# A change to a kernel

A Trainium2 kernel in Tile. Each change is traced through the code before it is run; then its result is given, and at the end why.

## The inputs

From the reference program:

~~~python
D_MODEL = 1024
BATCH = 1
SEQ = 512
DEPTH = 1
CHUNK = 64
HGRN_WIDTH = D_MODEL // 2
CONV_WIDTH = D_MODEL - HGRN_WIDTH
HGRN_EXPAND = 128
HGRN_HEADS = HGRN_WIDTH // HGRN_EXPAND
HGRN_HEAD_V = HGRN_WIDTH // HGRN_HEADS
CONV_KERNEL = 31
IN_COLS = 4 * HGRN_WIDTH + 2 * CONV_WIDTH
N_EXPERTS = 16
N_EXPERT_GROUPS = 4
EXPERTS_PER_GROUP = N_EXPERTS // N_EXPERT_GROUPS
TOP_K = 2
D_EXPERT = D_MODEL // 2
ALPHA = (2 * DEPTH) ** 0.25
BETA = (8 * DEPTH) ** -0.25
EPS = 1e-5
kernel_name = "hybrid_hgrn2_conformer_conv_grouped_moe_deepnorm"
_first_inputs = setup_inputs
_narrow_inputs = setup_inputs
~~~

The reference program's inputs, by name, type and shape:

~~~text
x: float32 [1, 512, 1024]
c: float32 [1, 1024]
ada_w: float32 [1, 1024, 6144]
ada_b: float32 [1, 6144]
w_in: float32 [1, 1024, 3072]
b_in: float32 [1, 3072]
hgrn_lb: float32 [1, 512]
hgrn_norm_w: float32 [1, 128]
conv_w: float32 [1, 31, 512]
conv_b: float32 [1, 512]
conv_ln_g: float32 [1, 512]
conv_ln_b: float32 [1, 512]
w_out: float32 [1, 1024, 1024]
b_out: float32 [1, 1024]
ln1_g: float32 [1, 1024]
ln1_b: float32 [1, 1024]
router_w: float32 [1024, 16]
router_bias: float32 [16]
w_gate: float32 [1, 16, 1024, 512]
w_up: float32 [1, 16, 1024, 512]
w_down: float32 [1, 16, 512, 1024]
ln2_g: float32 [1, 1024]
ln2_b: float32 [1, 1024]
~~~

## The kernel

This version passes the check below. Parts that the changes do not touch are left out, as marked.

~~~python
import math
from contextlib import ExitStack
from types import SimpleNamespace
import concourse.bass as bass
import concourse.tile as tile
from concourse import mybir
F32 = mybir.dt.float32
F32R = mybir.dt.float32r
F16 = mybir.dt.float16
BF16 = mybir.dt.bfloat16
I32 = mybir.dt.int32
AF = mybir.ActivationFunctionType
OP = mybir.AluOpType
AX = mybir.AxisListType
ET = mybir.EngineType
PSUM = bass.MemoryType.PSUM
T = 512
D = 1024
# ... lines 19 to 21 left out
EPS = 1e-5
def bcast_rows(ap, n, parts=128):
    return bass.AP(tensor=ap.tensor, offset=ap.offset, ap=[[0, parts], [1, n]])
def router(nc, tc, K, work, psum, lg_ps):
# ... lines 26 to 48 left out
    v.tensor_reduce(gm, gs, axis=AX.X, op=OP.max)
    eq = work.tile([128, 4, 4], F32, name="eq")
    v.tensor_tensor(eq, gs, gm[:, :, None].to_broadcast([128, 4, 4]), op=OP.is_equal)
    v.tensor_tensor(eq, eq, K.gcode[:, None, :].to_broadcast([128, 4, 4]), op=OP.mult)
    v.tensor_reduce(gm, eq, axis=AX.X, op=OP.max)
    v.tensor_tensor(eq, eq, gm[:, :, None].to_broadcast([128, 4, 4]), op=OP.is_equal)
    v.tensor_tensor(sel, sel, eq.rearrange("p t g -> p (t g)")[:, :, None].to_broadcast([128, 16, 4]), op=OP.mult)
# ... lines 56 to 58 left out
    pc = psum.tile([128, 2, 64], F32, name="pc")
# ... lines 60 to 62 left out
    v.tensor_tensor(code, sel3, K.eidx[:, None, :].to_broadcast([128, 4, 16]), op=OP.mult)
    hi = work.tile([128, 4], F32, name="hi")
    v.tensor_reduce(hi, code, axis=AX.X, op=OP.max)
    sel1 = work.tile([128, 4, 16], F32, name="sel1")
    v.tensor_tensor(sel1, code, hi[:, :, None].to_broadcast([128, 4, 16]), op=OP.is_equal)
# ... lines 68 to 70 left out
    v.tensor_reduce(ws[:, 0, :], wv, axis=AX.X, op=OP.add)
    v.tensor_tensor(wv, sel1, sg, op=OP.mult)
    v.tensor_reduce(ws[:, 1, :], wv, axis=AX.X, op=OP.add)
# ... lines 74 to 76 left out
    v.tensor_tensor(ws[:, 0, :], ws[:, 0, :], ws[:, 1, :], op=OP.subtract)
# ... lines 78 to 86 left out
    v.tensor_tensor(K.cnt, cnt, K.ebase, op=OP.subtract)
# ... lines 88 to 92 left out
    v.tensor_reduce(slot[:, 0, :], ps_, axis=AX.X, op=OP.add)
    v.tensor_tensor(ps_, sel1, pos, op=OP.mult)
    v.tensor_reduce(slot[:, 1, :], ps_, axis=AX.X, op=OP.add)
    v.tensor_tensor(slot[:, 0, :], slot[:, 0, :], slot[:, 1, :], op=OP.subtract)
    v.tensor_copy(K.slot, slot)
    for n, iot, dst, nc_ in ((32, K.iota32, K.dst32, 256), (64, K.iota64, K.dst64, 128)):
# ... lines 99 to 101 left out
        col = work.tile([128, 2, 4], F32, name="col", bufs=2)
        v.tensor_scalar(loi, K.slot, n - 1, None, op0=OP.bitwise_and)
        v.tensor_copy(lo, loi)
        v.tensor_tensor(col, slot, lo, op=OP.subtract)
        pi = psum.tile([128, nc_], F32, name="pi")
        i = 0
        for k in range(2):
            for t in range(4):
                oh = work.tile([128, 128], F16, name="oh", bufs=3)
                v.tensor_scalar(oh, iot, lo[:, k, t:t + 1], None, op0=OP.is_equal)
                rh = work.tile([128, nc_], F16, name=f"rh{n}", bufs=3)
                v.tensor_scalar(rh, K.iotac[:, 0:256:n // 32], col[:, k, t:t + 1], K.tokc[:, k, t:t + 1],
                                op0=OP.is_equal, op1=OP.mult)
                nc.tensor.matmul(pi, oh, rh, start=i == 0, stop=i == 7)
# ... lines 116 to 119 left out
        if n == 32:
            v.scalar_tensor_tensor(dst, pi, K.qm4, pad, op0=OP.add, op1=OP.add)
            v.tensor_scalar(K.idx, dst, 2047, None, op0=OP.bitwise_and)
        else:
            half = work.tile([128, nc_], F32, name="half")
            v.tensor_scalar(half, pi, 0.5, K.hm2, op0=OP.mult, op1=OP.add)
            v.tensor_tensor(dst, half, pad, op=OP.add)
def ident_const(nc, K, C, W):
    v, g = nc.vector, nc.gpsimd
    io = W.tile([128, 128], I32, name="io")
    g.iota(io, pattern=[[1, 128]], base=0, channel_multiplier=-1)
    K.ident = C.tile([128, 128], F32, name="ident")
    v.tensor_scalar(K.ident, io, 0.0, None, op0=OP.is_equal)
    K.rexp = C.tile([128, 4], F32, name="rexp")
    v.memset(K.rexp, -0.5)
def moe_consts(nc, K, C, W):
    v, g = nc.vector, nc.gpsimd
    io = W.tile([128, 128], I32, name="io")
    g.iota(io, pattern=[[1, 128]], base=0, channel_multiplier=-1)
    K.tri = C.tile([128, 128], BF16, name="tri")
    v.tensor_scalar(K.tri, io, 0.0, None, op0=OP.is_gt)
    K.onesb = C.tile([128, 128], BF16, name="onesb")
    v.memset(K.onesb, 1.0)
    io2 = W.tile([128, 256], I32, name="io2")
    g.iota(io2, pattern=[[32, 256]], base=0, channel_multiplier=0)
    K.iota256 = C.tile([128, 256], F16, name="iota256")
    v.tensor_copy(K.iota256, io2)
    K.iotac = K.iota256
    io6 = W.tile([128, 2, 64], I32, name="io6")
    g.iota(io6, pattern=[[0, 2], [1, 64]], base=0, channel_multiplier=0)
    K.iota64 = C.tile([128, 128], F16, name="iota64")
    v.tensor_copy(K.iota64, io6.rearrange("p a b -> p (a b)"))
    io3 = W.tile([128, 4, 32], I32, name="io3")
    g.iota(io3, pattern=[[0, 4], [1, 32]], base=0, channel_multiplier=0)
    K.iota32 = C.tile([128, 128], F16, name="iota32")
    v.tensor_copy(K.iota32, io3.rearrange("p a b -> p (a b)"))
    io4 = W.tile([128, 2, 4], I32, name="io4")
    g.iota(io4, pattern=[[2048, 2], [512, 4]], base=4, channel_multiplier=4)
    K.tokc = C.tile([128, 2, 4], F32, name="tokc")
    v.tensor_copy(K.tokc, io4)
    io5 = W.tile([128, 1], I32, name="io5")
    g.iota(io5, pattern=[[0, 1]], base=0, channel_multiplier=1)
    K.qm4 = C.tile([128, 1], F32, name="qm4")
    K.hm2 = C.tile([128, 1], F32, name="hm2")
    K.pad32 = C.tile([128, 1], F32, name="pad32")
    K.pad64 = C.tile([128, 1], F32, name="pad64")
# ... lines 166 to 170 left out
    v.tensor_scalar(K.pad32, K.pad32, K.qm4, 4096.0, op0=OP.subtract, op1=OP.add)
    v.tensor_scalar(K.pad64, K.pad64, K.hm2, 2048.0, op0=OP.subtract, op1=OP.add)
    K.gcode = C.tile([128, 4], F32, name="gcode")
    K.rank0 = C.tile([128, 16, 4], F32, name="rank0")
    K.eidx = C.tile([128, 16], F32, name="eidx")
    K.ebase = C.tile([128, 16], F32, name="ebase")
# ... lines 177 to 182 left out
    K.rbias = C.tile([128, 16], F32, name="rbias")
    K.wk = C.tile([128, 2, 4], F32, name="wk")
    K.slot = C.tile([128, 2, 4], I32, name="slot_i")
    K.cnt = C.tile([128, 16], I32, name="cnt_i")
def moe_tables(K, C):
    K.idx = C.tile([128, 256], I32, name="idx_i")
    K.dst32 = C.tile([128, 256], I32, name="dst32")
    K.dst64 = C.tile([128, 128], I32, name="dst64")
    K.g2q = C.tile([128, 256], F32, name="g2q")
    K.g2h = C.tile([128, 512], F32, name="g2h")
def moe_loads(nc, K, wp, w_gate, w_up, w_down):
    def load(e):
        gu, dn = [], []
        for k in range(8):
# ... lines 197 to 199 left out
            gu.append(w)
        for f in range(4):
            w = wp.tile([128, 1024], F32, name="wt")
            nc.sync.dma_start(w, w_down[e, f * 128:(f + 1) * 128, :])
            dn.append(w)
        return gu, dn
    return load
def moe(nc, tc, K, work, psum, wload, wpre, u2d, ysd):
    v, g, s, pe = nc.vector, nc.gpsimd, nc.scalar, nc.tensor
    u2q = u2d.rearrange("t (q c) -> (t q) c", q=4)
    W = dict(wpre)
    XE = [work.tile([128, 256], F32, name=f"xe{i}", bufs=1) for i in range(4)]
    HB = [work.tile([128, 256], F32, name=f"hb{i}", bufs=1) for i in range(4)]
    def gather(e, b):
        xg = work.tile([128, 256], F32, name="xg", bufs=6) if b < 2 else XE[b % 4]
        c = e * 16 + b
        g.indirect_dma_start(out=xg, out_offset=None, in_=u2q,
                             in_offset=bass.IndirectOffsetOnAxis(ap=K.idx[:, c:c + 1], axis=0))
        return xg
    def gu(e, b, xgs, hb):
# ... lines 220 to 223 left out
        pt = psum.tile([128, 2, 4, m], F32, name="pt", bufs=2)
        for i, xg in enumerate(xgs):
            for c in range(2):
                pe.transpose(pt[:, c, :, 32 * i:32 * i + 32], xg[:, c * 128:(c + 1) * 128], K.ident)
        xT = work.tile([128, 2, 4, m], F32, name="xT", bufs=2)
        v.tensor_copy(xT, pt)
        pg = psum.tile([128, 2, cw], F32, name="pg", bufs=2)
# ... lines 231 to 236 left out
        sl = work.tile([128, cw], F32, name="sl", bufs=2)
        s.activation(sl, pg[:, 0, :], AF.Silu)
        h = HB[hb][:, :cw]
        v.tensor_tensor(h, pg[:, 1, :], sl, op=OP.mult)
        return e, b, n, hb
    def dn(e, b, n, hb):
# ... lines 243 to 246 left out
        ph = psum.tile([128, n, 128], F32, name="ph", bufs=2)
        for c in range(n):
            pe.transpose(ph[:, c, :], h[:, c * 128:(c + 1) * 128], K.ident)
        hT = work.tile([128, n, 128], F32, name="hT", bufs=2)
        v.tensor_copy(hT, ph)
        dw = 1024 // nt
        po = psum.tile([128, dw], F32, name="po", bufs=2)
        wd = W[e][1]
        for f in range(4):
            j, c = divmod(f, n)
            for q in range(nt):
                pe.matmul(po[m * q:m * q + m, :], hT[:, c, j * m:j * m + m], wd[f][:, dw * q:dw * q + dw],
                          start=f == 0, stop=f == 3)
        o = work.tile([128, dw], F32, name="o", bufs=2)
        v.tensor_tensor(o, po, K.g2q if n == 1 else K.g2h, op=OP.mult)
        dst, c = (K.dst32, e * 16 + b) if n == 1 else (K.dst64, e * 8 + b // 2)
        g.indirect_dma_start(out=ysd.rearrange("r (q c) -> (r q) c", c=dw),
                             out_offset=bass.IndirectOffsetOnAxis(ap=dst[:, c:c + 1], axis=0), in_=o, in_offset=None)
    engines = (ET.PE, ET.Activation, ET.DVE, ET.Pool)
    def extras(e, first, second):
        n_e = nc.values_load(K.cnt[0:1, e:e + 1], engines=engines, min_val=0, max_val=512)
        def level(b, prev, xgs):
            hb = next(i for i in (0, 1) if i != prev[3])
# ... lines 270 to 276 left out
            if nx is None:
# ... lines 278 to 299 left out
def layer_stats(nc, K, work, z, n, tag):
    v = nc.vector
    st = work.tile([128, n // 512, 6], F32, name=tag + "st", bufs=2)
    for i in range(n // 512):
        v.bn_stats(st[:, i, :], z[:, i * 512:(i + 1) * 512])
    mv = work.tile([128, 3], F32, name=tag + "mv", bufs=2)
    v.bn_aggr(mv[:, 0:2], st.rearrange("p a b -> p (a b)"))
    v.tensor_scalar(mv[:, 1:2], mv[:, 1:2], EPS, None, op0=OP.add)
    nc.gpsimd.tensor_tensor(mv[:, 2:3], mv[:, 1:2], K.rexp[:, 0:1], op=OP.pow)
    return mv[:, 0:1], mv[:, 2:3]
def tail(nc, tc, K, work, ysd, out):
    v, g = nc.vector, nc.gpsimd
    rows = []
    for k in range(2):
        for t in range(4):
            r = work.tile([128, 1024], F32, name=f"r{k}", bufs=2)
            nc.sync.dma_start(r, ysd[k * 512 + t * 128:k * 512 + (t + 1) * 128, :])
            rows.append(r)
    for t in range(4):
        z = K.x1a[:, t, :]
        v.scalar_tensor_tensor(z, rows[t], K.wk[:, 0, t:t + 1], z, op0=OP.mult, op1=OP.add)
    for t in range(4):
        z = K.x1a[:, t, :]
        v.scalar_tensor_tensor(z, rows[4 + t], K.wk[:, 1, t:t + 1], z, op0=OP.mult, op1=OP.add)
        mean, rstd = layer_stats(nc, K, work, z, 1024, "f")
        y = work.tile([128, 1024], F32, name="yo", bufs=2)
        v.scalar_tensor_tensor(y, z, mean, K.ln2g, op0=OP.subtract, op1=OP.mult)
        v.scalar_tensor_tensor(y, y, rstd, K.ln2b, op0=OP.mult, op1=OP.add)
        nc.sync.dma_start(out[t * 128:(t + 1) * 128, :], y)
NCH = 8
Q4 = 11
# ... lines 331 to 345 stand in the diff
    cw = W.tile([31, 512], F32, name="cw")
    nc.gpsimd.dma_start(cw, I["conv_w"][0])
# ... lines 348 to 358 stand in the diff
    v.tensor_copy(K.convw.rearrange("p m j -> p (m j)"), pw[:, :124])
    K.nbf = C.tile([128, 4], F32, name="nbf")
    v.tensor_scalar(K.nbf, K.cols[:, 4:8], -1.0, None, op0=OP.mult)
class Views:
    def __init__(self, alloc):
        self.alloc = alloc
    def tile(self, shape, dt, name):
        n = math.prod(shape[1:])
        t = self.alloc()[:shape[0], :n]
        if dt != F32:
            t = t.bitcast(dt)
        if len(shape) == 3:
            t = t.rearrange("p (a b) -> p a b", a=shape[1])
        return t
# ... lines 373 to 382 stand in the diff
        return A.tile([128, 512], F32, name="t2", bufs=T2)
    def q4():
        return A.tile([128, 1024], F32, name="q4", bufs=Q4)
# ... lines 386 to 391 stand in the diff
    CV = Views(lambda: A.tile([128, 512], F32, name="cv", bufs=4))
    crow = V.tile([8, 128], F32, "crow")
    s.dma_start(crow, I["c"].rearrange("o (r c) -> (o r) c", c=128))
    X = K.X
    U = A.tile([128, 16, 512], F32R, name="U")
    ab = I["ada_b"]
    x_t = I["x"].rearrange("(t p) d -> t p d", p=128)
    xns = []
    for t in range(4):
        xt = q4()
        nc.sync.dma_start(xt, x_t[t])
        xns.append(xt)
    def ada_load(part, i, ring):
        k, c0 = i // 2, part * 2048 + (i % 2) * 1024
        w = ring()
        nc.sync.dma_start(w, I["ada_w"][k * 128:(k + 1) * 128, c0:c0 + 1024])
        return w
    def ada_mul(pa, i, w):
        for jj in range(2):
            j = (i % 2) * 2 + jj
            pe.matmul(pa[32 * j:32 * j + 32, :], condr[:, i // 2, :], w[:, jj * 512:(jj + 1) * 512],
                      start=i < 2, stop=i >= 14)
    def ada_bias(part, b_):
        g.dma_start(b_, bass.AP(tensor=ab.tensor, offset=ab.offset + part * 2048, ap=[[512, 4], [0, 32], [1, 512]]))
        return b_
    early = [ada_load(0, i, q4 if i < 7 else w4) for i in range(11)]
    ident_const(nc, K, K.C, V)
    pc = ms()
    pe.transpose(pc[:, :8], crow, K.ident[:8, :8])
    cond = A.tile([128, 8], F32, name="cond")
    s.activation(cond, pc[:, :8], AF.Sigmoid)
    v.tensor_tensor(cond, cond, pc[:, :8], op=OP.mult)
    condr = A.tile([128, 8, 32], F32, name="condr")
    v.tensor_copy(condr, cond[:, :, None].to_broadcast([128, 8, 32]))
    rows, cw = load_smalls(nc, K, CV, I)
    bias1 = ada_bias(0, A.tile([128, 512], F32, name="cv", bufs=4))
    pa = ms()
    for i in range(4):
        ada_mul(pa, i, early[i])
    st = [layer_stats(nc, K, A, xns[0], 1024, "x")]
    for t in range(4):
        if t < 3:
            st.append(layer_stats(nc, K, A, xns[t + 1], 1024, "x"))
        mean, rstd = st[t]
        v.tensor_scalar(xns[t], xns[t], mean, rstd, op0=OP.subtract, op1=OP.mult)
    for k in range(8):
        p = pj()
        for t in range(4):
            pe.transpose(p[:, t * 128:(t + 1) * 128], xns[t][:, k * 128:(k + 1) * 128], K.ident)
        s.activation(X[:, k, :], p, AF.Copy)
        if k < 7:
            ada_mul(pa, 4 + k, early[4 + k])
    for i in range(11, 16):
        early.append(ada_load(0, i, q4 if i < 15 else w4))
    turn_smalls(nc, K, K.C, psum, rows, cw)
    moe_consts(nc, K, K.C, V)
    mix_consts(nc, K, K.C, V)
    for i in range(11, 16):
        ada_mul(pa, i, early[i])
    mrow = t2()
    v.tensor_tensor(mrow, pa, bias1, op=OP.add)
    pm = ms()
    for c in range(4):
        pe.transpose(pm[:, c * 128:(c + 1) * 128], mrow[:, c * 128:(c + 1) * 128], K.ident)
    mcol = A.tile([128, 4, 4], F32, name="mcol")
    v.tensor_copy(mcol, pm.rearrange("p (c j r) -> p c j r", c=4, j=4)[:, :, :, 0])
    v.tensor_scalar(mcol[:, :, 2:4], mcol[:, :, 2:4], 1.0, None, op0=OP.add)
    def modulated(k):
        sh, sc = mcol[:, k % 4, k // 4:k // 4 + 1], mcol[:, k % 4, 2 + k // 4:3 + k // 4]
        s.activation(U[:, k, :], X[:, k, :], AF.Identity, bias=sh, scale=sc)
        v.tensor_scalar(X[:, k, :], X[:, k, :], sc, sh, op0=OP.mult, op1=OP.add)
        v.tensor_tensor(U[:, 8 + k, :], X[:, k, :], U[:, k, :].bitcast(F32), op=OP.subtract)
    w_in, w_out = I["w_in"], I["w_out"]
    srcs = [w_in[st * 256:(st + 1) * 256, gi * 512:(gi + 1) * 512] for gi in (4, 5, 1, 0, 2, 3) for st in range(4)]
    srcs += [w_out[st * 256:(st + 1) * 256, n * 512:(n + 1) * 512] for n in range(2) for st in range(4)]
    raws, parts = {}, {}
    ahead = [26]
    def fetch(i):
        if i < ahead[0] and i not in raws:
            raws[i] = w4().rearrange("p (k n) -> p k n", k=2)
            nc.sync.dma_start(raws[i], srcs[i].rearrange("(k p) n -> p k n", p=128))
    def split(i, eng=None):
        if i < len(srcs) and i not in parts:
            fetch(i)
            if i == 31:
                H, L = (A.tile([128, 1024], F32, name="w4", bufs=W4).bitcast(F32R).rearrange("p (k n) -> p k n", k=2)
                        for _ in range(2))
            else:
                H = A.tile([128, 2, 512], F32R, name="wH", bufs=WB)
                L = A.tile([128, 2, 512], F32R, name="wL", bufs=WB)
            s.activation(H, raws[i], AF.Copy)
            (eng or g).tensor_tensor(L, raws[i], H.bitcast(F32), op=OP.subtract)
            parts[i] = H, L
    def step(i, out, channel_major):
# ... lines 486 to 495 stand in the diff
                    prods = ((U[:, k, sl], H[:, kk, :]), (U[:, k, sl], L[:, kk, :]), (U[:, 8 + k, sl], H[:, kk, :]))
# ... lines 497 to 513 stand in the diff
    split(0)
    modulated(0)
    modulated(1)
    split(1)
    for k in range(2, 8):
        modulated(k)
    ap_ = A.tile([128, 4, 542], F32, name="apad")
    g.memset(ap_[:, :, 0:30], 0.0)
    ca = []
    for m, p in enumerate(project(0, True)):
        t_ = A.tile([128, 512], F32, name="cv", bufs=4)
        s.activation(t_, p, AF.Identity, bias=col(K, "b_in", 16 + m))
        ca.append(t_)
    for m, p in enumerate(project(1, True)):
        sgm = t2()
# ... lines 529 to 535 stand in the diff
    part = [A.tile([128, 512], F32, name="cpart", bufs=4) for _ in range(4)]
    nd = 31 - NACT
    def conv_act(m, j):
        def f():
            pr = part[m] if j == nd else t2()
# ... lines 541 to 546 stand in the diff
            w = K.convw[:, m, j:j + 1]
            if j == 0:
                v.tensor_scalar(acc[m], ap_[:, m, 0:512], w, col(K, "conv_b", m), op0=OP.mult, op1=OP.add)
# ... lines 550 to 579 stand in the diff
        v.scalar_tensor_tensor(q_[h], pq[h], col(K, "b_in", h), sgm, op0=OP.add, op1=OP.mult)
    dec = A.tile([128, 4, NCH], F32, name="dec")
    ext = A.tile([128, 4, 2, NCH], F32, name="ext")
    def decays(h):
        b = bs[h]
        bf = b.rearrange("p c i -> p (c i)")
        nc.sync.dma_start(spill[0, h], bf)
        nc.sync.dma_start(spill[1, h], q_[h])
        nc.sync.dma_start(spill[2, h], kk_[h])
# ... lines 589 to 626 stand in the diff
                          for x in (p, q_[h], SC[h], K.cmask4))
        for t in range(4):
            sl = slice(t * 128, (t + 1) * 128)
            pe.matmul(p5[:, t, :, 1, :], kk_[h][:, sl], q5[:, t, :, 1, :], start=True, stop=True)
            for c in range(2):
                r = t * 128 + c * 64
                pe.matmul(p[64 * c:64 * c + 32, r:r + 32], kk_[h][:, r:r + 32], q_[h][:, r:r + 32], start=True, stop=True)
        for c in range(2):
            v.copy_predicated(m5[:, :, c, 1, :], c5[:, :, c, 1, :], p5[:, :, c, 1, :])
# ... lines 636 to 687 stand in the diff
                      skip_group_check=True)
            for i in range(2):
                c = 2 * t + i
# ... lines 691 to 706 stand in the diff
                                   so[t][:, h * 128:(h + 1) * 128], op0=OP.mult, op1=OP.mult)
        return ha
    def turn(h, ha):
# ... lines 710 to 777 stand in the diff
        ga, be = col(K, "conv_ln_g", m), col(K, "conv_ln_b", m)
# ... lines 779 to 785 stand in the diff
    nc.sync.dma_start(xz, I["x"].rearrange("(t p) d -> p t d", p=128))
    bc = {}
    for nm, src in (("bo", I["b_out"]), ("g1", modd[0:2, :]), ("sh2", modd[2:4, :]), ("sc2", modd[4:6, :]),
# ... lines 789 to 842 stand in the diff
        sl = slice(t * 128, (t + 1) * 128)
        for k in range(8):
            H, L = parts[28 + k // 2]
# ... lines 846 to 851 stand in the diff
            norm2(t - 1)
        if t >= 2:
            logits(t - 2)
    norm2(3)
    logits(2)
    logits(3)
def general(nc, tc, K, A, ms, bad, spill, SC, t2):
    v, g, s, pe = nc.vector, nc.gpsimd, nc.scalar, nc.tensor
    flag = nc.values_load(bad[0:1, 0:1], engines=(ET.PE, ET.Activation, ET.DVE, ET.Pool), min_val=0, max_val=1)
    with tc.If(flag > 0):
        for h in range(4):
            v.memset(SC[h], 0.0)
        for h in range(4):
            bqk = []
            for i in range(3):
                t_ = t2()
                g.dma_start(t_, spill[i, h])
                bqk.append(t_)
            b, q, k = bqk
            for lv in range(7):
                x_ = t2()
                if lv:
# ... lines 874 to 876 left out
                    mid = bv[:, :, 0, n - 1:n].to_broadcast([128, nb, n])
                    v.tensor_tensor(xv[:, :, 1, :], bv[:, :, 1, :], mid, op=OP.subtract)
                    v.tensor_tensor(xv[:, :, 0, :], mid, bv[:, :, 0, :], op=OP.subtract)
                    s.activation(x_, x_, AF.Exp)
                    v.tensor_tensor(xv[:, :, 1, :], xv[:, :, 1, :], qv[:, :, 1, :], op=OP.mult)
                    v.tensor_tensor(xv[:, :, 0, :], xv[:, :, 0, :], kv[:, :, 0, :], op=OP.mult)
                    left = right = x_
                else:
                    left, right = k, q
                p = ms()
                for t in range(4):
                    sl = slice(t * 128, (t + 1) * 128)
                    pe.matmul(p[:, sl], left[:, sl], right[:, sl], start=True, stop=True)
                v.copy_predicated(SC[h].rearrange("p (t j) -> p t j", t=4), K.lmask[:, lv, None, :].to_broadcast([128, 4, 128]),
                                  p.rearrange("p (t j) -> p t j", t=4))
# ... lines 892 to 898 stand in the diff
    v.memset(K.smask.rearrange("p (c i) -> p c i", i=64)[:, :, 0:1], 0.0)
    st = W.tile([128, 3, 128], I32, name="st")
    g.iota(st[:, 0, :], pattern=[[0, 128]], base=0, channel_multiplier=1)
    g.iota(st[:, 1, :], pattern=[[1, 128]], base=0, channel_multiplier=0)
    v.tensor_tensor(st[:, 2, :], st[:, 0, :], st[:, 1, :], op=OP.bitwise_xor)
    lt = W.tile([128, 128], F32, name="lt")
    v.tensor_tensor(lt, st[:, 0, :], st[:, 1, :], op=OP.is_lt)
    K.lmask = C.tile([128, 7, 128], mybir.dt.uint8, name="lmask")
    K.cmask = W.tile([128, 128], F32, name="cmask")
    sh = W.tile([128, 128], I32, name="sh")
    v.tensor_scalar(K.lmask[:, 0, :], st[:, 2, :], 0.0, None, op0=OP.is_equal)
    v.tensor_copy(K.cmask, K.lmask[:, 0, :])
    for lv in range(1, 7):
        v.tensor_scalar(sh, st[:, 2, :], lv - 1, None, op0=OP.logical_shift_right)
        v.scalar_tensor_tensor(K.lmask[:, lv, :], sh, 1.0, lt, op0=OP.is_equal, op1=OP.mult)
        v.tensor_tensor(K.cmask, K.cmask, K.lmask[:, lv, :], op=OP.max)
    K.cmask4 = C.tile([128, 512], mybir.dt.uint8, name="cmask4")
    v.tensor_copy(K.cmask4.rearrange("p (t j) -> p t j", t=4), K.cmask[:, None, :].to_broadcast([128, 4, 128]))
def hybrid(tc, ctx, I, out):
    nc = tc.nc
    K = SimpleNamespace()
    modd = nc.dram_tensor("modd", (8, 512), F32, kind="Internal").ap()
    spill = nc.dram_tensor("spill", (3, 4, 128, 512), F32, kind="Internal").ap()
    u2d = nc.dram_tensor("u2d", (T, D), F32, kind="Internal").ap()
    ysd = nc.dram_tensor("ysd", (2 * T + 64, D), F32, kind="Internal").ap()
    C = ctx.enter_context(tc.tile_pool(name="C", bufs=1))
    K.C = C
    K.X = C.tile([128, 8, 512], F32, name="X")
    with tc.tile_pool(name="ps", bufs=1, space=PSUM) as ps:
        with tc.tile_pool(name="A", bufs=1) as A, tc.manual_schedule():
            mixer(nc, tc, K, I, ps, A, modd, spill, u2d)
    K.x1a = K.X.rearrange("p (t a) n -> p t (a n)", t=4)
    with tc.tile_pool(name="tb", bufs=1) as tb, tc.tile_pool(name="wp", bufs=36) as wp:
        moe_tables(K, tb)
        nc.gpsimd.dma_start(K.g2q, bass.AP(tensor=modd.tensor, offset=modd.offset + 6 * 512, ap=[[256, 4], [0, 32], [1, 256]]))
        nc.gpsimd.dma_start(K.g2h, bass.AP(tensor=modd.tensor, offset=modd.offset + 6 * 512, ap=[[512, 2], [0, 64], [1, 512]]))
        load = moe_loads(nc, K, wp, I["w_gate"][0], I["w_up"][0], I["w_down"][0])
        pre = {0: load(0), 1: load(1)}
        with tc.tile_pool(name="rp", bufs=1, space=PSUM) as rp, tc.tile_pool(name="rw", bufs=1) as rw:
            router(nc, tc, K, rw, rp, [K.lg[:, t, :] for t in range(4)])
        with tc.tile_pool(name="mp", bufs=1, space=PSUM) as mp, tc.tile_pool(name="mw", bufs=1) as mw:
            moe(nc, tc, K, mw, mp, load, pre, u2d, ysd)
    with tc.tile_pool(name="tw", bufs=1) as tw:
        K.ln2g = tw.tile([128, D], F32, name="ln2g")
        K.ln2b = tw.tile([128, D], F32, name="ln2b")
        nc.scalar.dma_start(K.ln2g, bcast_rows(I["ln2_g"], D))
        nc.scalar.dma_start(K.ln2b, bcast_rows(I["ln2_b"], D))
        tail(nc, tc, K, tw, ysd, out)
_INS = ["x", "c", "ada_w", "ada_b", "w_in", "b_in", "hgrn_norm_w", "conv_w", "conv_b", "conv_ln_g", "conv_ln_b",
        "w_out", "b_out", "ln1_g", "ln1_b", "router_w", "router_bias", "w_gate", "w_up", "w_down", "ln2_g", "ln2_b"]
def kernel(**inputs):
    import numpy as _np
    import concourse.bacc as _bacc
    from concourse.bass_utils import run_bass_kernel_spmd as _run
    nc = _bacc.Bacc("TRN2", target_bir_lowering=False, num_devices=1)
    arrays, I = {}, {}
    for name in _INS:
        a = _np.ascontiguousarray(inputs[name])
        arrays[f"in_{name}_dram"] = a
        I[name] = nc.dram_tensor(f"in_{name}_dram", a.shape, mybir.dt.from_np(a.dtype), kind="ExternalInput").ap()
    for name in ("x", "ada_w", "w_in", "w_out"):
        I[name] = I[name][0]
    out = nc.dram_tensor("out_0_dram", (1, T, D), F32, kind="ExternalOutput").ap()
    with tile.TileContext(nc) as tc:
        with ExitStack() as ctx:
            hybrid(tc, ctx, I, out[0])
    r = _run(nc, [arrays], core_ids=[0])
    return r.results[0]["out_0_dram"]
~~~

## The check

Each version is built for the chip and then run in the instruction-level simulator with its race detector on. The run must end, and the outputs must be finite and agree with the reference within bounds. A version can fail by a data race, a semaphore race, a deadlock, NaN or inf, wrong values, a read of memory that it has not written, or a refusal by the build. The simulator fills memory that was never written with NaN and refuses most reads of bytes that still belong to an earlier tile. Tile gives a tile its slot at its first write; tiles of one tag take their slots in the order in which the code first writes them, while other ready work may be reordered; a deadlock over slots is found when the kernel is built.

## Change 1, to the kernel above

~~~diff
--- before.py
+++ after.py
@@ -331,15 +331,14 @@
 T2 = 8
 W4 = 4
 WB = 3
-NACT = 8
-SB = 4
+NACT = 9
 LIM = 80.0
 def load_smalls(nc, K, W, I):
     rows = W.tile([128, 128], F32, name="rows")
     nc.vector.memset(rows, 0.0)
     r = 0
     K.c0 = {}
-    for nm, n in (("b_in", 24), ("conv_b", 4), ("conv_ln_g", 4), ("conv_ln_b", 4)):
+    for nm, n in (("b_in", 24), ("conv_b", 4), ("conv_ln_g", 4), ("conv_ln_b", 4), ("hgrn_norm_w", 1)):
         nc.gpsimd.dma_start(rows[r:r + n, :], I[nm].rearrange("o (r c) -> (o r) c", c=128))
         K.c0[nm] = r
         r += n
@@ -348,11 +347,11 @@
     return rows, cw
 def turn_smalls(nc, K, C, psum, rows, cw):
     v = nc.vector
-    pt = psum.tile([128, 512], F32, name="ms", bufs=4)
+    pt = psum.tile([128, 512], F32, name="ms", bufs=3)
     nc.tensor.transpose(pt[:, :128], rows, K.ident)
     K.cols = C.tile([128, 64], F32, name="cols")
     v.tensor_copy(K.cols, pt[:, :64])
-    pw = psum.tile([128, 512], F32, name="ms", bufs=4)
+    pw = psum.tile([128, 512], F32, name="ms", bufs=3)
     for m in range(4):
         nc.tensor.transpose(pw[:, m * 31:(m + 1) * 31], cw[:, m * 128:(m + 1) * 128], K.ident[:31, :31])
     K.convw = C.tile([128, 4, 31], F32, name="convw")
@@ -373,10 +372,23 @@
 def col(K, nm, i):
     c = K.c0[nm] + i
     return K.cols[:, c:c + 1]
+class Load:
+    def __init__(self, eng, base, per):
+        self.eng, self.base, self.per, self.at = eng, base, per, 0.0
+    def __getattr__(self, name):
+        f = getattr(self.eng, name)
+        def call(out, *a, **k):
+            n = math.prod(out.shape[1:])
+            self.at += 1.0 if "dma" in name else self.base + self.per * n
+            return f(out, *a, **k)
+        return call
 def mixer(nc, tc, K, I, psum, A, modd, spill, u2d):
-    v, g, s, pe = nc.vector, nc.gpsimd, nc.scalar, nc.tensor
+    v, g, s = Load(nc.vector, 0.1, 0.001), Load(nc.gpsimd, 0.1, 0.0022), Load(nc.scalar, 0.2, 0.0008)
+    pe = Load(nc.tensor, 0.0, 0.00042)
     def ms():
-        return psum.tile([128, 512], F32, name="ms", bufs=4)
+        return psum.tile([128, 512], F32, name="ms", bufs=3)
+    def pa_():
+        return psum.tile([128, 512], F32, name="pa", bufs=1)
     def pj():
         return psum.tile([128, 512], F32, name="pj", bufs=4)
     def t2():
@@ -386,6 +398,8 @@
     def q4pair():
         a = [q4() for _ in range(2)]
         return [a[i // 2][:, (i % 2) * 512:(i % 2 + 1) * 512] for i in range(4)]
+    def bb():
+        return A.tile([128, 512], F32, name="bb", bufs=4)
     def w4():
         return A.tile([128, 1024], F32, name="w4", bufs=W4)
     V = Views(t2)
@@ -486,10 +500,10 @@
         split(i + 2)
         fetch(i + 4)
         H, L = parts[i]
-        for kk in range(2):
-            k = (i % 4) * 2 + kk
-            for m in range(4):
-                sl = slice(m * 128, (m + 1) * 128)
+        for m in range(4):
+            sl = slice(m * 128, (m + 1) * 128)
+            for kk in range(2):
+                k = (i % 4) * 2 + kk
                 if channel_major:
                     prods = ((H[:, kk, sl], U[:, k, :]), (H[:, kk, sl], U[:, 8 + k, :]), (L[:, kk, sl], U[:, k, :]))
                 else:
@@ -497,17 +511,20 @@
                 for j, (x, y) in enumerate(prods):
                     pe.matmul(out[m], x, y, start=k == 0 and j == 0, stop=k == 7 and j == 2)
     dve, act = [], []
-    def fill(nd, na):
-        for q, n in ((dve, nd), (act, na)):
-            for _ in range(min(n, len(q))):
-                q.pop(0)()
-    def project(gi, channel_major, between=None, nd=0, na=0):
+    def fill(all_=False):
+        for e in (v, s, g):
+            e.at = max(e.at, pe.at - 8.0)
+        while dve and (all_ or v.at < pe.at):
+            dve.pop(0)()
+        while act and (all_ or (s.at < pe.at and g.at < pe.at)):
+            act.pop(0)()
+    def project(gi, channel_major, between=None):
         out = [pj() for _ in range(4)]
         for st in range(4):
             step(gi * 4 + st, out, channel_major)
             if between:
                 between(st)
-            fill(nd, na)
+            fill()
         return out
     for i in range(4):
         fetch(i)
@@ -529,7 +546,6 @@
         s.activation(sgm, p, AF.Sigmoid, bias=col(K, "b_in", 20 + m))
         v.tensor_tensor(ap_[:, m, 30:542], ca[m], sgm, op=OP.mult)
     b = I["b_in"]
-    g.dma_start(K.nw, bcast_rows(I["hgrn_norm_w"], 128))
     g.dma_start(K.bvo, bass.AP(tensor=b.tensor, offset=b.offset + 1024, ap=[[0, 128], [512, 2], [1, 512]]))
     g.dma_start(K.rbias, bcast_rows(I["router_bias"], 16))
     acc = [A.tile([128, 512], F32, name="cv", bufs=4) for _ in range(4)]
@@ -541,6 +557,7 @@
             s.activation(pr, ap_[:, m, j:j + 512], AF.Copy, scale=K.convw[:, m, j:j + 1])
             if j > nd:
                 g.tensor_tensor(part[m], part[m], pr, op=OP.add)
+        f.m = m
         return f
     def conv_dve(m, j):
         def f():
@@ -550,30 +567,39 @@
             else:
                 v.scalar_tensor_tensor(acc[m], ap_[:, m, j:j + 512], w, acc[m], op0=OP.mult, op1=OP.add)
         return f
+    def conv_sum(m):
+        def f():
+            while act and act[0].m <= m:
+                act.pop(0)()
+            v.tensor_tensor(acc[m], acc[m], part[m], op=OP.add)
+        return f
     for m in range(4):
-        dve += [conv_dve(m, j) for j in range(nd)]
+        dve += [conv_dve(m, j) for j in range(nd)] + [conv_sum(m)]
         act += [conv_act(m, j) for j in range(nd, 31)]
     kk_ = q4pair()
     q_ = q4pair()
     bs = []
-    pf = project(2, True, nd=6, na=2)
+    pf = project(2, True)
+    fa = []
     for h in range(4):
         s.activation(kk_[h], pf[h], AF.Sigmoid, bias=K.nbf[:, h:h + 1], scale=-1.0)
-    fa = []
-    for h in range(4):
         a_ = t2()
         s.activation(a_, pf[h], AF.Abs, bias=col(K, "b_in", 4 + h))
-        f_ = A.tile([128, NCH, 64], F32, name="bb", bufs=4).rearrange("p c i -> p (c i)")
+        f_ = bb()
         v.tensor_scalar(f_, pf[h], col(K, "b_in", 4 + h), 0.0, op0=OP.add, op1=OP.min)
         fa.append((a_, f_))
     def logs(h):
-        a_, f_ = fa[h]
-        s.activation(a_, a_, AF.Exp, scale=-1.0)
-        s.activation(a_, a_, AF.Ln, bias=1.0)
-        v.tensor_tensor(a_, f_, a_, op=OP.subtract)
-        v.tensor_tensor_scan(f_, K.smask, a_, 0.0, op0=OP.mult, op1=OP.add)
-        bs.append(f_.rearrange("p (c i) -> p c i", c=NCH))
-    pq = project(3, True, between=logs, nd=5, na=2)
+        if h:
+            return
+        for a_, f_ in fa:
+            s.activation(a_, a_, AF.Exp, scale=-1.0)
+        for a_, f_ in fa:
+            s.activation(a_, a_, AF.Ln, bias=1.0)
+        for a_, f_ in fa:
+            v.tensor_tensor(a_, f_, a_, op=OP.subtract)
+            v.tensor_tensor_scan(f_, K.smask, a_, 0.0, op0=OP.mult, op1=OP.add)
+            bs.append(f_.rearrange("p (c i) -> p c i", c=NCH))
+    pq = project(3, True, between=logs)
     for h in range(4):
         sgm = t2()
         s.activation(sgm, pq[h], AF.Sigmoid, bias=col(K, "b_in", h))
@@ -589,38 +615,63 @@
         df = t2()
         d = df.rearrange("p (c i) -> p c i", c=NCH)
         v.tensor_tensor(d, b, b[:, :, 31:32].to_broadcast([128, NCH, 64]), op=OP.subtract)
+        e2f = t2()
+        v.tensor_tensor(e2f.rearrange("p (c i) -> p c i", c=NCH), b[:, :, 63:64].to_broadcast([128, NCH, 64]), b,
+                        op=OP.subtract)
         v.tensor_copy(ext[:, h, 0, :], d[:, :, 0])
         v.tensor_scalar(ext[:, h, 1, :], d[:, :, 63], -1.0, None, op0=OP.mult)
-        ef = t2()
-        s.activation(ef, bf, AF.Exp)
         e3 = t2()
         s.activation(e3, df, AF.Exp)
         s.activation(df, df, AF.Exp, scale=-1.0)
-        e2f = t2()
-        v.tensor_tensor(e2f.rearrange("p (c i) -> p c i", c=NCH), b[:, :, 63:64].to_broadcast([128, NCH, 64]), b,
-                        op=OP.subtract)
         s.activation(e2f, e2f, AF.Exp)
+        ef = t2()
+        s.activation(ef, bf, AF.Exp)
         g.tensor_tensor(X[:, h, :], q_[h], ef, op=OP.mult)
+        g.tensor_tensor(X[:, 4 + h, :], kk_[h], e2f, op=OP.mult)
         v.tensor_copy(dec[:, h, :], ef.rearrange("p (c i) -> p c i", c=NCH)[:, :, 63])
-        g.tensor_tensor(X[:, 4 + h, :], kk_[h], e2f, op=OP.mult)
         v.tensor_tensor(q_[h], q_[h], e3, op=OP.mult)
         v.tensor_tensor(kk_[h], kk_[h], df, op=OP.mult)
+    def ada_rest(i):
+        pa = pa_()
+        w = [ada_load(i + 1, j, w4) for j in range(3)]
+        b_ = ada_bias(i + 1, bb())
+        for j in range(16):
+            if j + 3 < 16:
+                w.append(ada_load(i + 1, j + 3, w4))
+            ada_mul(pa, j, w[j])
+            yield
+        mr = bb()
+        v.tensor_tensor(mr, pa, b_, op=OP.add)
+        if i == 1:
+            v.tensor_scalar(mr[0:64], mr[0:64], 1.0, None, op0=OP.add)
+        for j in range(4):
+            g.dma_start(modd[i * 4 + j:i * 4 + j + 1, :], mr[32 * j:32 * j + 1, :])
+        rows2.append(mr)
+        yield
+    rows2 = []
+    def ada_chain():
+        for i in range(2):
+            yield from ada_rest(i)
+    adas = ada_chain()
+    def more_ada(n):
+        for _ in range(n):
+            next(adas, None)
     vt = q4pair()
-    pv = project(4, False, between=decays, nd=4, na=2)
+    pv = project(4, False, between=decays)
     for t, p in enumerate(pv):
         v.tensor_tensor(vt[t], p, K.bvo[:, 0, :], op=OP.add)
     exm = A.tile([128, 1], F32, name="exm")
-    v.tensor_reduce(exm, ext.rearrange("p a b c -> p (a b c)"), axis=AX.X, op=OP.max)
     exr = A.tile([1, 1], F32, name="exr")
     bad = A.tile([1, 1], I32, name="bad")
     def check():
+        v.tensor_reduce(exm, ext.rearrange("p a b c -> p (a b c)"), axis=AX.X, op=OP.max)
         px = ms()
         pe.transpose(px[0:1, 0:128], exm, K.ident)
         v.tensor_reduce(exr, px[0:1, 0:128], axis=AX.X, op=OP.max)
         v.tensor_scalar(bad, exr, LIM, None, op0=OP.is_gt)
     SC = q4pair()
     for h in range(4):
-        v.memset(SC[h], 0.0)
+        g.memset(SC[h], 0.0)
     def scores(h):
         p = ms()
         p5, q5, m5, c5 = (x.rearrange("p (t c u i) -> p t c u i", c=2, u=2, i=32)
@@ -636,52 +687,48 @@
             rows = slice(64 * c, 64 * c + 32)
             v.copy_predicated(m5[rows, :, c, 0, :], c5[rows, :, c, 0, :], p5[rows, :, c, 0, :])
     SS = {}
-    def states(h):
+    def heads(h):
         pk = ms()
         for t in range(4):
             sl = slice(t * 128, (t + 1) * 128)
             pe.transpose(pk[:, sl], X[:, 4 + h, sl], K.ident)
         kT = t2()
         s.activation(kT, pk, AF.Copy)
-        return kT
-    def states2(h, kT):
-        S = A.tile([128, 7, 128], F32, name="S", bufs=SB)
-        pu = None
+        scores(h)
+        if h == 0:
+            check()
+        S = A.tile([128, 7, 128], F32, name="S", bufs=4)
+        pu = [ms(), ms()]
+        us = []
         for c in range(7):
-            if c % 4 == 0:
-                pu = ms()
             t, r = c // 2, (c % 2) * 64
-            u_ = pu[:, (c % 4) * 128:(c % 4 + 1) * 128]
-            pe.matmul(u_, kT[r:r + 64, t * 128:(t + 1) * 128], vt[t][r:r + 64, h * 128:(h + 1) * 128],
+            us.append(pu[c // 4][:, (c % 4) * 128:(c % 4 + 1) * 128])
+            pe.matmul(us[c], kT[r:r + 64, t * 128:(t + 1) * 128], vt[t][r:r + 64, h * 128:(h + 1) * 128],
                       start=True, stop=True)
-            if c == 0:
-                v.tensor_copy(S[:, 0, :], u_)
-            else:
-                v.scalar_tensor_tensor(S[:, c, :], S[:, c - 1, :], dec[:, h, c:c + 1], u_, op0=OP.mult, op1=OP.add)
+        v.tensor_copy(S[:, 0, :], us[0])
+        for c in range(1, 7):
+            v.scalar_tensor_tensor(S[:, c, :], S[:, c - 1, :], dec[:, h, c:c + 1], us[c], op0=OP.mult, op1=OP.add)
         SS[h] = S
-    kTs = {}
-    def heads(st):
-        kTs[st] = states(st)
-        scores(st)
-        if st == 0:
-            check()
-        states2(st, kTs[st])
-    po = project(5, False, between=heads, nd=1, na=2)
+    po = project(5, False, between=heads)
     so = q4pair()
     for t, p in enumerate(po):
         v.tensor_tensor(so[t], p, K.bvo[:, 1, :], op=OP.add)
         sgm = t2()
         s.activation(sgm, so[t], AF.Sigmoid)
         g.tensor_tensor(so[t], so[t], sgm, op=OP.mult)
-        g.tensor_tensor(so[t].rearrange("p (h j) -> p h j", h=4), so[t].rearrange("p (h j) -> p h j", h=4),
-                        K.nw[:, None, :].to_broadcast([128, 4, 128]), op=OP.mult)
+    more_ada(4)
+    fill()
     general(nc, tc, K, A, ms, bad, spill, SC, t2)
-    def put_h(i, p):
-        s.activation(U[:, i, :], p, AF.Copy)
-        v.tensor_tensor(U[:, 8 + i, :], p, U[:, i, :].bitcast(F32), op=OP.subtract)
+    def put_h(i, p, gain=None):
+        if gain is None:
+            s.activation(U[:, i, :], p, AF.Copy)
+            v.tensor_tensor(U[:, 8 + i, :], p, U[:, i, :].bitcast(F32), op=OP.subtract)
+        else:
+            s.activation(U[:, i, :], p, AF.Copy, scale=gain)
+            v.scalar_tensor_tensor(U[:, 8 + i, :], p, gain, U[:, i, :].bitcast(F32), op0=OP.mult, op1=OP.subtract)
     def outputs(h):
         S = SS[h]
-        p = ms()
+        p = pj()
         for t in range(4):
             sl = slice(t * 128, (t + 1) * 128)
             pe.matmul(p[:, sl], SC[h][:, sl], vt[t][:, h * 128:(h + 1) * 128], start=True, stop=False,
@@ -691,16 +738,15 @@
                 if c:
                     pe.matmul(p[64 * i:64 * i + 64, sl], X[:, h, c * 64:(c + 1) * 64], S[:, c - 1, :],
                               start=False, stop=i == 1, skip_group_check=True)
-        return p
-    def rms(h, p):
         sq = t2()
         s.activation(sq, p, AF.Square)
-        r_ = A.tile([128, 2, 4], F32, name="rr", bufs=2)
+        r_ = A.tile([128, 2, 4], F32, name="rr", bufs=3)
         v.tensor_reduce(r_[:, 0, :], sq.rearrange("p (t j) -> p t j", t=4), axis=AX.X, op=OP.add)
         v.tensor_scalar(r_[:, 0, :], r_[:, 0, :], 1.0 / 128, EPS, op0=OP.mult, op1=OP.add)
         g.tensor_tensor(r_[:, 1, :], r_[:, 0, :], K.rexp, op=OP.pow)
-        return r_
-    def gated(h, p, r_):
+        return p, r_
+    def gated(h):
+        p, r_ = ph[h]
         ha = t2().rearrange("p (t j) -> p t j", t=4)
         for t in range(4):
             v.scalar_tensor_tensor(ha[:, t, :], p[:, t * 128:(t + 1) * 128], r_[:, 1, t:t + 1],
@@ -710,68 +756,43 @@
         pt = ms()
         for t in range(4):
             pe.transpose(pt[:, t * 128:(t + 1) * 128], ha[:, t, :], K.ident)
-        return pt
-    def ada_rest(i):
-        pa = pj()
-        w = [ada_load(i + 1, j, w4) for j in range(3)]
-        b_ = ada_bias(i + 1, t2())
-        for j in range(16):
-            if j + 3 < 16:
-                w.append(ada_load(i + 1, j + 3, w4))
-            ada_mul(pa, j, w[j])
-            yield
-        mr = t2()
-        v.tensor_tensor(mr, pa, b_, op=OP.add)
-        for j in range(4):
-            g.dma_start(modd[i * 4 + j:i * 4 + j + 1, :], mr[32 * j:32 * j + 1, :])
-        yield
-    def ada_chain():
-        for i in range(2):
-            yield from ada_rest(i)
-    adas = ada_chain()
-    def more_ada(n):
-        for _ in range(n):
-            next(adas, None)
-    ph, rh, hh = {}, {}, {}
-    for h in range(4):
-        ph[h] = outputs(h)
-        rh[h] = rms(h, ph[h])
-        fill(6, 3)
-        more_ada(3)
-        if h:
-            hh[h - 1] = gated(h - 1, ph[h - 1], rh[h - 1])
-            pt = turn(h - 1, hh[h - 1])
-            more_ada(2)
-            put_h(h - 1, pt)
-    hh[3] = gated(3, ph[3], rh[3])
-    more_ada(4)
-    put_h(3, turn(3, hh[3]))
-    fill(200, 200)
-    for m in range(4):
-        v.tensor_tensor(acc[m], acc[m], part[m], op=OP.add)
+        put_h(h, pt, col(K, "hgrn_norm_w", 0))
+    ph = {}
+    ph[0] = outputs(0)
+    more_ada(3)
+    ph[1] = outputs(1)
+    ha = gated(0)
+    more_ada(3)
+    for h in range(1, 4):
+        turn(h - 1, ha)
+        if h < 3:
+            ph[h + 1] = outputs(h + 1)
+        ha = gated(h)
+        fill()
+        more_ada(4)
+    turn(3, ha)
+    fill(True)
     more_ada(100)
     cn = []
     cmv = A.tile([128, 4, 8], F32, name="cmv")
+    ahead[0] = len(srcs)
+    fetch(26)
+    fetch(27)
     for t in range(4):
-        p = ms()
+        p = ms() if t else pa_()
         for m in range(4):
             pe.transpose(p[:, m * 128:(m + 1) * 128], acc[m][:, t * 128:(t + 1) * 128], K.ident)
         mv = cmv[:, t, :]
-        st = mv[:, 2:8]
-        v.bn_stats(st, p)
-        v.bn_aggr(mv[:, 0:2], st)
-        v.tensor_scalar(mv[:, 1:2], mv[:, 1:2], EPS, None, op0=OP.add)
-        g.tensor_tensor(mv[:, 2:3], mv[:, 1:2], K.rexp[:, 0:1], op=OP.pow)
-        cn.append((p, mv))
+        v.bn_stats(mv[:, 2:8], p)
+        v.bn_aggr(mv[:, 0:2], mv[:, 2:8])
+        cn.append(p)
+    v.tensor_scalar(cmv[:, :, 1], cmv[:, :, 1], EPS, None, op0=OP.add)
+    g.tensor_tensor(cmv[:, :, 2], cmv[:, :, 1], K.rexp, op=OP.pow)
     for t in range(4):
-        p, mv = cn[t]
         c_ = t2()
-        v.tensor_scalar(c_, p, mv[:, 0:1], mv[:, 2:3], op0=OP.subtract, op1=OP.mult)
+        v.tensor_scalar(c_, cn[t], cmv[:, t, 0:1], cmv[:, t, 2:3], op0=OP.subtract, op1=OP.mult)
         cn[t] = c_
-    ahead[0] = len(srcs)
-    fetch(26)
-    fetch(27)
-    for m in range(4):
+    def conv_out(m):
         p = ms()
         for t in range(4):
             pe.transpose(p[:, t * 128:(t + 1) * 128], cn[t][:, m * 128:(m + 1) * 128], K.ident)
@@ -779,7 +800,7 @@
         sgm = t2()
         s.activation(sgm, p, AF.Sigmoid, bias=be, scale=ga)
         l_ = t2()
-        v.tensor_scalar(l_, p, ga, be, op0=OP.mult, op1=OP.add)
+        s.activation(l_, p, AF.Identity, bias=be, scale=ga)
         v.tensor_tensor(l_, l_, sgm, op=OP.mult)
         put_h(4 + m, l_)
     xz = X.rearrange("p (t a) n -> p t (a n)", t=4)
@@ -789,54 +810,89 @@
                     ("l1g", I["ln1_g"]), ("l1b", I["ln1_b"])):
         bc[nm] = q4()
         g.dma_start(bc[nm], bcast_rows(src, 1024))
+    late = A.tile([128, 7, 128], F32, name="S", bufs=4)
+    rw, rws = (late[:, i, :].rearrange("p (k e) -> p k e", k=8) for i in range(2))
+    g.dma_start(rw, I["router_w"].rearrange("(k p) e -> p k e", p=128))
+    out = [pj() for _ in range(4)]
+    step(24, out, False)
+    conv_out(0)
+    conv_out(1)
+    step(25, out, False)
+    conv_out(2)
+    conv_out(3)
+    step(26, out, False)
     g.tensor_tensor(bc["bo"], bc["bo"], bc["g1"], op=OP.mult)
-    g.tensor_scalar(bc["sc2"], bc["sc2"], 1.0, 0.0, op0=OP.add, op1=OP.add)
     for t in range(4):
         v.scalar_tensor_tensor(xz[:, t, :], xz[:, t, :], ALPHA, bc["bo"], op0=OP.mult, op1=OP.add)
+    pm = ms()
+    mod2 = late[:, 2, 0:32].rearrange("p (i c j) -> p i c j", i=2, c=4)
+    for i in range(2):
+        for c in range(4):
+            pe.transpose(pm[:, c * 128:(c + 1) * 128], rows2[i][:, c * 128:(c + 1) * 128], K.ident)
+        v.tensor_copy(mod2[:, i], pm.rearrange("p (c j r) -> p c j r", c=4, j=4)[:, :, :, 0])
+        pm = ms()
+    shr = t2()
+    for k in range(8):
+        v.tensor_scalar(rws[:, k, :], rw[:, k, :], mod2[:, 1, k % 4, k // 4:k // 4 + 1], None, op0=OP.mult)
+    step(27, out, False)
+    for hf in range(2):
+        v.tensor_copy(shr.rearrange("p (c r) -> p c r", c=4), mod2[:, 0, :, 2 + hf:3 + hf].to_broadcast([128, 4, 128]))
+        for c in range(4):
+            k = hf * 4 + c
+            pe.matmul(pm[:, :16], shr[:, c * 128:(c + 1) * 128], rw[:, k, :], start=k == 0, stop=k == 7)
+    lg0 = A.tile([128, 16], F32, name="lg0")
+    v.tensor_copy(lg0, pm[:, :16])
+    zst = A.tile([128, 4, 2, 6], F32, name="zst4")
     def residual(t, n, p, eng):
         ns = slice(n * 512, (n + 1) * 512)
         y = t2()
         v.tensor_tensor(y, p, bc["g1"][:, ns], op=OP.mult)
         eng.tensor_tensor(xz[:, t, ns], xz[:, t, ns], y, op=OP.add)
-    rw = A.tile([128, 8, 16], F32, name="rw")
-    g.dma_start(rw, I["router_w"].rearrange("(k p) e -> p k e", p=128))
-    p0 = project(6, False)
     for t in range(4):
-        residual(t, 0, p0[t], g)
+        residual(t, 0, out[t], g)
     split(30)
     split(31)
+    def stats(t):
+        mv = A.tile([128, 3], F32, name="zmv", bufs=4)
+        v.bn_aggr(mv[:, 0:2], zst[:, t].rearrange("p a b -> p (a b)"))
+        v.tensor_scalar(mv[:, 1:2], mv[:, 1:2], EPS, None, op0=OP.add)
+        g.tensor_tensor(mv[:, 2:3], mv[:, 1:2], K.rexp[:, 0:1], op=OP.pow)
+        return mv[:, 0:1], mv[:, 2:3]
     zt = {}
     def norm1(t):
         z = xz[:, t, :]
-        mean, rstd = layer_stats(nc, K, A, z, 1024, "z")
-        norm(t, z, z, mean, rstd, bc["l1g"], bc["l1b"])
-    def norm(t, dst, src, mean, rstd, gain, shift):
-        v.scalar_tensor_tensor(dst, src, mean, gain, op0=OP.subtract, op1=OP.mult)
+        v.bn_stats(zst[:, t, 1, :], z[:, 512:1024])
+        mean, rstd = stats(t)
+        v.scalar_tensor_tensor(z, z, mean, bc["l1g"], op0=OP.subtract, op1=OP.mult)
         if t >= 2:
-            v.scalar_tensor_tensor(dst, dst, rstd, shift, op0=OP.mult, op1=OP.add)
+            v.scalar_tensor_tensor(z, z, rstd, bc["l1b"], op0=OP.mult, op1=OP.add)
         else:
-            s.activation(dst, dst, AF.Copy, scale=rstd)
-            g.tensor_tensor(dst, dst, shift, op=OP.add)
+            s.activation(z, z, AF.Copy, scale=rstd)
+            g.tensor_tensor(z, z, bc["l1b"], op=OP.add)
     def norm2(t):
         z = xz[:, t, :]
-        mean, rstd = layer_stats(nc, K, A, z, 1024, "z")
-        u2 = q4()
-        norm(t, u2, z, mean, rstd, bc["sc2"], bc["sh2"])
-        nc.sync.dma_start(u2d[t * 128:(t + 1) * 128, :], u2)
-        zt[t] = u2
+        for i in range(2):
+            v.bn_stats(zst[:, t, i, :], z[:, i * 512:(i + 1) * 512])
+        mean, rstd = stats(t)
+        n2 = q4()
+        v.tensor_scalar(n2, z, mean, rstd, op0=OP.subtract, op1=OP.mult)
+        zt[t] = n2
     def logits(t):
-        u2 = zt[t]
+        n2 = zt[t]
         uT = q4().rearrange("p (k j) -> p k j", k=8)
         for hf in range(2):
             p = ms()
             for k in range(4):
                 kk = hf * 4 + k
-                pe.transpose(p[:, k * 128:(k + 1) * 128], u2[:, kk * 128:(kk + 1) * 128], K.ident)
+                pe.transpose(p[:, k * 128:(k + 1) * 128], n2[:, kk * 128:(kk + 1) * 128], K.ident)
             s.activation(uT[:, hf * 4:hf * 4 + 4, :], p.rearrange("p (k j) -> p k j", k=4), AF.Copy)
         pl = ms()
         for k in range(8):
-            pe.matmul(pl[:, :16], uT[:, k, :], rw[:, k, :], start=k == 0, stop=k == 7)
-        v.tensor_copy(K.lg[:, t, :], pl[:, :16])
+            pe.matmul(pl[:, :16], uT[:, k, :], rws[:, k, :], start=k == 0, stop=k == 7)
+        v.tensor_tensor(K.lg[:, t, :], pl[:, :16], lg0, op=OP.add)
+        g.tensor_tensor(n2, n2, bc["sc2"], op=OP.mult)
+        g.tensor_tensor(n2, n2, bc["sh2"], op=OP.add)
+        nc.sync.dma_start(u2d[t * 128:(t + 1) * 128, :], n2)
         s.activation(xz[:, t, :], xz[:, t, :], AF.Copy, scale=ALPHA)
     for t in range(4):
         p = pj()
@@ -846,6 +902,9 @@
             for j, (x, y) in enumerate(((U[:, k, sl], H[:, k % 2, :]), (U[:, k, sl], L[:, k % 2, :]),
                                         (U[:, 8 + k, sl], H[:, k % 2, :]))):
                 pe.matmul(p, x, y, start=k == 0 and j == 0, stop=k == 7 and j == 2)
+        if t == 0:
+            for i in range(4):
+                v.bn_stats(zst[:, i, 0, :], xz[:, i, 0:512])
         residual(t, 1, p, v)
         norm1(t)
         if t >= 1:
@@ -892,7 +951,6 @@
 def mix_consts(nc, K, C, W):
     v, g = nc.vector, nc.gpsimd
     K.bvo = C.tile([128, 2, 512], F32, name="bvo")
-    K.nw = C.tile([128, 128], F32, name="nw")
     K.lg = C.tile([128, 4, 16], F32, name="lg")
     K.smask = C.tile([128, 512], BF16, name="smask")
     v.memset(K.smask, 1.0)
~~~

### Trace

1. The hunks, in order.
- `NACT` 8→9, `SB` removed; `hgrn_norm_w` becomes row 36 of `rows`.
- PSUM tag "ms" 4→3 slots; new tag "pa", 1 slot.
- `Load` wraps the engines; `bb()` added, same bytes as the old "bb".
- `step` swaps its m and kk loops; `fill` is paced by `Load.at`.
- `K.nw` removed; `conv_sum` joins the `dve` queue.
- `logs` does all four heads at h=0; `decays` reordered.
- `ada_rest` moves up, uses "pa" and "bb", adds 1 to `mr[0:64]`.
- `heads` merges `states` and `states2`; seven matmuls into `pu = [ms(), ms()]` are issued first, the VectorE chain afterwards.
- `outputs` uses "pj"; the norm gain moves into `put_h`; "rr" gets 3 slots.
- Conv statistics batched; router weights live in an "S" slot; logits are rebuilt as `rws` plus `lg0`; `zst` holds the statistics.

2. PSUM space. "ms" 3, "pa" 1 and "pj" 4 tiles of [128, 512] fp32 take one bank each, 8 banks in all. It fits exactly.

3. "ms" slots in `heads(h)`. The order is `pk`, the `p` of `scores`, `px` (h=0 only), `pu[0]`, `pu[1]`.
- `pk` is released by the copy to `kT`, and `p` by the `copy_predicated` lines.
- For h=0, `pu[0]` needs the slot of `pk`; `pu[1]` needs that of `p`.
- Both releasers are issued before the matmuls, so no cycle forms.

4. The matmuls into `pu`. The operands are `kT[r:r + 64, ...]` and `vt[t][r:r + 64, ...]` with `r = (c % 2) * 64`.

| c | operand partitions | output |
|---|---|---|
| 0 | 0–63 | `pu[0]` columns 0–127 |
| 1 | 64–127 | `pu[0]` columns 128–255 |
| 2 | 0–63 | `pu[0]` columns 256–383 |
| 3 | 64–127 | `pu[0]` columns 384–511 |
| 4, 5, 6 | 0–63, 64–127, 0–63 | `pu[1]` |

The stationary operand has 128 columns, so each output covers all four quadrants of the bank. The Trainium skill, "TensorE: Matmul & The Clock Gate", states that the row position of a matmul follows the start partition of its operands and that matmuls in distinct row groups run concurrently. So c=0 and c=1 are different row tiles writing one bank.

5. Does anything keep c=0 and c=1 apart?
- Old code: `v.tensor_copy(S[:, 0, :], u_)` read the bank after c=0. The c=1 write to that bank had to follow that VectorE read, which followed c=0's completion. That chain held for every c.
- New code: `v.tensor_copy(S[:, 0, :], us[0])` comes after the whole matmul loop, so that chain of waits is gone.
- c=0 and c=1 read the same `kT` and `vt[0]` and write disjoint columns, so neither touches bytes that the other writes. Tile gives two TensorE instructions queue order only.
- The Trainium skill, "PSUM — Partial Sum Buffer", states that different row tiles may not access one bank at the same time, that software must synchronise them, and that such writes raise a collision.

No printed line orders the pair. This is a PSUM bank conflict, first at h=0, repeated for c=1/2, 2/3, 4/5 and 5/6 in every head. Accumulation bits play no part, since each matmul has `start=True, stop=True`.

6. `scores` for comparison. Its operands `kk_[h][:, r:r + 32]` span all 128 partitions. Only the output partitions differ, so these are column tiles, which that same page allows in one bank.

7. `step` after the swap. `k = (i % 4) * 2 + kk`, and each `out[m]` is its own bank. k=0, j=0 still opens each group at i%4=0, and k=7, j=2 closes it. The direct calls 24..27 give i%4 = 0..3, matching the old `project(6)`. Step 26 reads `U[:, 4]` and `U[:, 5]` with their low halves, after `conv_out(0)` and `(1)`; step 27 follows `conv_out(3)`.

8. "t2" slots (8).
- `logs(0)` holds four `a_`, freed by the scans. Conv temporaries are freed by their own GpSimd add.
- `decays` holds four: `df`, `e2f`, `e3`, `ef`.
- Later, `cn` holds four and `conv_out` adds two, for six.
- `shr` is first written after step 27.

The count stays within 8 on the printed lines.

9. "bb" slots (4).
- The four `f_` are last read in `decays` and by the spill DMA, all during `project(4)`.
- The first `more_ada(4)` comes after `project(5)`, so `b_` finds a slot.
- Then come `b_`, `mr` (kept in `rows2`), `b_`, `mr`: four at most.
- The second `pa` waits for `v.tensor_tensor(mr, pa, b_)` of the first, issued earlier.
- `cn[0]` takes "pa" after `more_ada(100)`.

No slot cycle here.

10. "pj" in `outputs`. `ph[h]` is freed by `gated(h)`, and at most two are live. `po` is read before `outputs(0)`. For the conv, `cn` holds "pa" plus three "ms" tiles, all released by the normalising `tensor_scalar` loop. `late` takes an "S" slot after `outputs(3)` has read `SS[3]`.

11. `conv_sum(m)` drains every `act` entry with `.m <= m` before adding `part[m]`. `nd = 22`, so taps 22..30 go to ScalarE and 0..21 to VectorE. `fill(True)` empties both queues before `acc` is transposed.

12. The gain. After `turn`, partitions are the head's value channel, and `col(K, "hgrn_norm_w", 0)` is column 36 of `K.cols`, inside 64. A per-partition gain equals the old gain along `j`.

13. Modulation values.
- `modd` rows 0–1 are g1, 2–3 sh2, 4–5 sc2, 6–7 g2. For i=1, `mr[0:64]` covers j=0,1, that is sc2, and gets +1 before the DMA; this replaces the removed GpSimd add.
- `mod2[:, i, c, j]` is element j·512 + c·128 + p.
- `rws` uses `mod2[:, 1, k % 4, k // 4]`, sc2 at channel k·128 + p.
- `shr` uses j = 2 + hf of part 0, that is sh2, so `lg0` = sh2·rw on every partition.
- Logits are `n2`·(sc2·rw) + `lg0`, the same algebra as before.
- `n2` is scaled in place after its transposes, an order Tile tracks.

14. `zst`. Slot `[:, i, 0]` is written at t=0, after `residual(i, 0)`. Slot `[:, t, 1]` is written in `norm1` after `residual(t, 1)`. `norm2` rewrites both before `stats`. Every read has a writer.

15. "w4" with `more_ada` beside `fetch`. Chunks 24 and 25 are split in steps 22 and 23, and `ahead` blocks 26 until the ada chain ends. The "q4" total (11) and the SBUF sum of the later router and MoE pools depend on left-out lines and cannot be formed; SBUF change is small, since `rw` and `nw` go and `zst`, `lg0` come.

16. Weighing. Slots, values and new reads close on printed lines. The one open fault is step 5: back-to-back TensorE writes from row tiles at partitions 0 and 64 into one bank, with the VectorE reads that separated them moved out of the loop. It recurs in every head and is met in `project(5)`, ahead of any effect on output values. The forecast is a PSUM bank conflict reported as a data race.

Verdict before the run: it fails with a data race (chance of passing: 22 in 100).

### Result

The version failed with a data race.

~~~text
PsumBankConflict: PSUM bank conflict (core 0): PE WRITE(ms_1446) and the earlier PE WRITE(ms_1446) both use PSUM bank 0, partitions 0-31, and nothing orders them: the earlier instruction is PE instruction #596 and engine PE is only synchronized with PE instructions through #594. PSUM collision: two Tensor Engine matmuls from different row tiles (stationary operands at SBUF partitions 0 and 64, tiling mode 64x128) write the same PSUM bank quadrant (partitions 0-127 and 0-127) without ordering. The PE array runs different row tiles of one tiling mode concurrently; on trn2 this is NRT error 1004 (PSUM_COLLISION) at 4 or more fp32 columns per matmul and silently wrong sums at 1-2 columns.
Prior Instruction I-1448 :  PE Matmult wait:S[Activation_49]>=112 out=[dt.float32@ms_1446_set:[[512, 128], [1, 128]]] in=[dt.float32@q4_1149_set:[[1024, 64], [1, 128]], dt.float32@t2_1421_set:[[512, 64], [1, 128]]] start_tensor_calc=True stop_tensor_calc=True tile_size=(64, 128) tile_position=(0, 0) 
Current Instruction I-1449 :  PE Matmult out=[dt.float32@ms_1446_set+128:[[512, 128], [1, 128]]] in=[dt.float32@q4_1149_set+65536:[[1024, 64], [1, 128]], dt.float32@t2_1421_set+32768:[[512, 64], [1, 128]]] start_tensor_calc=True stop_tensor_calc=True tile_size=(64, 128) tile_position=(64, 0) 
~~~

## Trying a fix

Step 5 found this fault. `ms_1446` is `pu[0]`: I-1448 is c=0 at `tile_position=(0, 0)`, I-1449 is c=1 at (64, 0), output `+128`. A repair can order the row tiles or part their banks; `pu[c % 2]` parts them and keeps the merged loop.

~~~diff
--- before.py
+++ after.py
@@ -703,5 +703,5 @@
         for c in range(7):
             t, r = c // 2, (c % 2) * 64
-            us.append(pu[c // 4][:, (c % 4) * 128:(c % 4 + 1) * 128])
+            us.append(pu[c % 2][:, t * 128:(t + 1) * 128])
             pe.matmul(us[c], kT[r:r + 64, t * 128:(t + 1) * 128], vt[t][r:r + 64, h * 128:(h + 1) * 128],
                       start=True, stop=True)
~~~

Even c (0, 2, 4, 6) fills the four 128-column slices of `pu[0]` from partitions 0–63; odd c (1, 3, 5) fills three slices of `pu[1]` from 64–127. Each bank then sees one row tile, for which queue order suffices. The VectorE chain still reads `us[c]` in order. Tile count, slot order and space stay as they were. What remains is a fault after `project(5)` that the stop hid, in the reworked logits or statistics; none shows on the printed lines. Chance of passing: 85 in 100.

The patched version passed the check.

The run confirms that parting the row tiles by bank cures the fault, in the simulator; the patched version was not run on a chip. The patch adds no wait, though the one for the slot of `pu[1]` now comes at c=1 instead of c=4. The merged matmul loop stays, so the patch keeps what the change set out to do there. The later fault that the forecast allowed for did not appear. Change 1's other hunks ran only together, so none is proven alone, and the printed code shows no other place to mend.

## Why change 1 failed

The deciding rule is in the Trainium skill, "PSUM — Partial Sum Buffer": different row tiles must not write one bank at the same time, and software has to order them.

Before the change, a VectorE read of `u_` followed each matmul, and the next write to that bank waited for it.

A chip would be harmed too: each matmul writes 128 fp32 columns, and that page measured error 1004 from 4 columns up (not run here).

The trace in hindsight. Steps 4 and 5 decided it.

Three statements were false without changing the finding. Step 5, "That chain held for every c": at c=4 the old code took a fresh `ms()` tile, so a different bank separated c=3 from c=4. Step 6, "Only the output partitions differ": the columns `r:r + 32` differ too; what is shared is the row tile.

Step 15 said that the "q4" total depends on left-out lines, but every `q4()` and `q4pair()` call is printed in the kernel or the diff. `xns` and the first seven chunks of `early` fill the 11 slots, and the later code never holds more at once. Only the SBUF sum of the later router and MoE pools rests on left-out lines. The build accepted both, and the patched version's pass in the simulator shows no second fault in steps 7 to 14.

To carry over. When matmuls whose operands start at different partitions (here 0 and 64) are pulled together back to back, list the PSUM bank that each one writes. Check whether a read by another engine, now moved away, was what kept two row tiles out of one bank at the same time.
